# A change to a kernel

A Trainium2 kernel in Tile for eight cores. Each change is traced through the code before it is run; then its result is given, and at the end why.

## The inputs

From the reference program:

~~~python
D_MODEL = 1024
BATCH = 1
SEQ = 256
DEPTH = 2
CHUNK = 64
N_MIXERS = 2
N_SSM_LAYERS = (DEPTH + N_MIXERS - 1) // N_MIXERS
N_ATTN_LAYERS = DEPTH // N_MIXERS
SSM_GROUP = 16
SSM_GROUPS = D_MODEL // SSM_GROUP
SSM_STATE = 64
DT_MIN = 1e-3
DT_MAX = 1e-1
DIFF_HEAD_DIM = 64
DIFF_HEADS = D_MODEL // (2 * DIFF_HEAD_DIM)
V_HEAD_DIM = 2 * DIFF_HEAD_DIM
ROPE_THETA = 10000.0
Q_BLOCK = 128
N_EXPERT_GROUPS = 4
EXPERTS_PER_GROUP = 8
TOP_K = 2
D_EXPERT = D_MODEL // 4
EPS = 1e-6
kernel_name = "hybrid_s5_diffattn_hiermoe_stream"
_drawn_inputs = setup_float32
def setup_float32(seed: int = 0) -> dict:
    key = jax.random.key(0)
    ks = jax.random.split(key, 32)
    f32 = jnp.float32
    def nrm(k, shape, scale):
        return jax.random.normal(k, shape, f32) * scale
    NA, NB, L = N_SSM_LAYERS, N_ATTN_LAYERS, DEPTH
    G, P, HG = SSM_GROUPS, SSM_STATE, SSM_GROUP
    NG, NE, F = N_EXPERT_GROUPS, EXPERTS_PER_GROUP, D_EXPERT
    D = D_MODEL
    n_idx = jnp.arange(P, dtype=f32)
    return {
        'x': nrm(ks[0], (BATCH, SEQ, D), 1.0),
        'norm_mix_g': 1.0 + nrm(ks[1], (L, D), 0.02),
        'norm_ffn_g': 1.0 + nrm(ks[2], (L, D), 0.02),
        'final_norm_g': 1.0 + nrm(ks[3], (D,), 0.02),
        'ssm_w_in': nrm(ks[4], (NA, D, D), D ** -0.5),
        'ssm_lam_re': -0.5 + nrm(ks[5], (NA, G, P), 0.01),
        'ssm_lam_im': math.pi * n_idx + nrm(ks[6], (NA, G, P), 0.01),
        'ssm_log_dt': jax.random.uniform(ks[7], (NA, G), f32, math.log(DT_MIN), math.log(DT_MAX)),
        'ssm_b_re': nrm(ks[8], (NA, G, P, HG), (0.5 / HG) ** 0.5),
        'ssm_b_im': nrm(ks[9], (NA, G, P, HG), (0.5 / HG) ** 0.5),
        'ssm_c_re': nrm(ks[10], (NA, G, HG, P), (0.5 / P) ** 0.5),
        'ssm_c_im': nrm(ks[11], (NA, G, HG, P), (0.5 / P) ** 0.5),
        'ssm_d': nrm(ks[12], (NA, D), 1.0),
        'ssm_w_glu': nrm(ks[13], (NA, D, 2 * D), D ** -0.5),
        'attn_w_qkv': nrm(ks[14], (NB, D, 3 * D), D ** -0.5),
        'attn_lambda_q1': nrm(ks[15], (NB, DIFF_HEAD_DIM), 0.1),
        'attn_lambda_k1': nrm(ks[16], (NB, DIFF_HEAD_DIM), 0.1),
        'attn_lambda_q2': nrm(ks[17], (NB, DIFF_HEAD_DIM), 0.1),
        'attn_lambda_k2': nrm(ks[18], (NB, DIFF_HEAD_DIM), 0.1),
        'attn_subln_g': 1.0 + nrm(ks[19], (NB, V_HEAD_DIM), 0.02),
        'attn_w_o': nrm(ks[20], (NB, D, D), D ** -0.5),
        'moe_w_router_group': nrm(ks[21], (L, D, NG), D ** -0.5),
        'moe_b_router_group': nrm(ks[22], (L, NG), 0.01),
        'moe_w_router_expert': nrm(ks[23], (L, D, NG, NE), D ** -0.5),
        'moe_b_router_expert': nrm(ks[24], (L, NG, NE), 0.01),
        'moe_w_gate': nrm(ks[25], (L, NG, NE, D, F), D ** -0.5),
        'moe_w_up': nrm(ks[26], (L, NG, NE, D, F), D ** -0.5),
        'moe_w_down': nrm(ks[27], (L, NG, NE, F, D), F ** -0.5),
    }
def setup_float32(seed=0):
    import zlib
    import numpy as np
    out = dict(_drawn_inputs(seed))
    spreads = {}
    factors = {'final_norm_g': 3.013, 'ssm_lam_re': 8.0, 'attn_subln_g': 3.108}
    for name, (base, spread) in spreads.items():
        noise = np.random.default_rng([zlib.crc32(name.encode()), seed]).standard_normal(out[name].shape)
        drawn = base * np.exp(spread * noise) if base else spread * noise
        out[name] = __import__('jax').numpy.asarray(drawn.astype(out[name].dtype))
    for name, factor in factors.items():
        out[name] = (out[name] * factor).astype(out[name].dtype)
    return out
def setup_inputs():
    return {k: jnp.asarray(v).astype(jnp.bfloat16) for k, v in setup_float32(0).items()}
~~~

## The kernel

This version passes the check below. Parts that the changes do not touch are left out, as marked.

~~~python
import math
import numpy as np
import ml_dtypes
from concourse import mybir
import concourse.bass as bass
F32 = mybir.dt.float32
BF = mybir.dt.bfloat16
AF = mybir.ActivationFunctionType
ALU = mybir.AluOpType
AX = mybir.AxisListType
G8 = [list(range(8))]
C8 = ("core_a", "core_b", "hbm")
EPS = 1e-6
# ... lines 14 to 32 left out
def _constants():
    bf = ml_dtypes.bfloat16
    ident = np.eye(128, dtype=np.float32)
# ... lines 36 to 49 left out
def kernel(tc, ins, outs):
# ... lines 51 to 53 left out
    V, A, PE, GP, SP = nc.vector, nc.scalar, nc.tensor, nc.gpsimd, nc.sync
    c1n, f2n = _constants()
    c1d = nc.inline_tensor(c1n, name="constb1")
    f2d = nc.inline_tensor(f2n, name="constf2")
    SYNC = mybir.DependencyInfo(mybir.DependencyClass.Sync, mybir.DependencyReason.DATA)
    H = [slice(0, 128), slice(128, 256)]
    with tc.sbuf_pool(name="sb", bufs=1) as sb, tc.sbuf_pool(name="wk", bufs=2) as wk, \
            tc.sbuf_pool(name="k4", bufs=9) as k4, \
            tc.psum_pool(name="pw", bufs=1) as warmp, tc.manual_schedule():
        cur = [sb]
        def T(name, shape, dt=BF):
            return cur[0].tile(shape, dt, name=name)
        def K4(shape, dt=BF):
            return k4.tile(shape, dt, name="k4", tag="k4")
        def W(n, s, d=F32):
            return wk.tile(s, d, name=n, tag=n)
        psum = [None]
        def P(shape, dt=F32):
            return psum[0].tile(shape, dt, name="ps", tag="b")
        gates = [None]
        def load(dst, src):
            i = SP.dma_start(out=dst, in_=src)
            if gates[0] is not None:
                tc.add_manual_dep(i.ins, gates[0].ins.name, SYNC, reason="load gate")
            return i
        def bc(ap, axis, shape):
# ... lines 80 to 94 stand in the diff
        cre_n = T("cre_n", [128, 2, 64])
        cim_n = T("cim_n", [128, 2, 64])
        w_in = T("w_in", [128, 8, 128])
        xown = T("xown", [128, 2, 128])
        wglu = T("wglu", [128, 8, 2, 128])
        wr = T("wr", [128, 2, 36])
        brg = T("brg", [128, 2, 4])
        bre = T("bre", [128, 2, 32])
        lamv = T("lamv", [128, 4, 64])
# ... lines 104 to 121 stand in the diff
            smalls = []
            def later(dst, src):
                smalls.append((dst, src))
            def some(n):
                for dst, src in smalls[:n]:
                    SP.dma_start(out=dst, in_=src)
                del smalls[:n]
            own = bass.ds(pid * 128, 128)
            later(vecb[:, 0:1], ins["ssm_d"].rearrange("o c -> c o"))
            later(vecb[:, 1:2], ins["norm_mix_g"][1:2, own].rearrange("o c -> c o"))
            later(vecb[:, 2:3], ins["norm_ffn_g"][0:1, own].rearrange("o c -> c o"))
            later(vecb[:, 3:4], ins["norm_ffn_g"][1:2, own].rearrange("o c -> c o"))
            later(vecb[:, 4:5], ins["attn_subln_g"].rearrange("o c -> c o"))
            later(xown[:], xv[:, :, own])
            for l in range(2):
                later(wr[:, l, 0:4], ins["moe_w_router_group"][l, own, :])
                later(wr[:, l, 4:36], ins["moe_w_router_expert"][l, own].rearrange("p g e -> p (g e)"))
            later(brg[:], ins["moe_b_router_group"].rearrange("l g -> (l g)").partition_broadcast(128))
            later(bre[:], ins["moe_b_router_expert"].rearrange("l g e -> (l g e)").partition_broadcast(128))
            for i, n in enumerate(["attn_lambda_q1", "attn_lambda_k1", "attn_lambda_q2", "attn_lambda_k2"]):
                later(lamv[:, i], ins[n][0].partition_broadcast(128))
            later(gfr[:], ins["final_norm_g"][own].partition_broadcast(128))
# ... lines 144 to 169 stand in the diff
            for _ in range(n):
                PE.matmul(wbank[:, 0:256], lhsT=wz[:, 0:128], rhs=wz[:], start=True, stop=True)
        def collective(dsts, n):
            return tc.collective(replica_groups=G8, shared_outs=[d[:] for d in dsts], sems=n)
        def send(cc, i, dst, src, kind="repeat", pat="R p f -> S p R f"):
            inc = cc.remote_dma_broadcast_einops(dst, src, remote_sem=cc.sems[i], **{kind: pat})
            cc.wait_inc(cc.sems[i], inc, acquire=[dst])
        wbank = warmp.tile([128, 512], F32, name="wbank")
# ... lines 178 to 184 stand in the diff
        sublf = T("sublf", [128, 1], F32)
        lamp = T("lamp", [128, 2, 64], F32); lams = T("lams", [128, 2], F32); nlam = T("nlam", [128, 1], F32)
        with tc.psum_pool(name="ps1", bufs=3) as p1, tc.psum_pool(name="pss", bufs=1) as pss, \
                tc.sbuf_pool(name="s1", bufs=1) as s1:
            psum[0] = p1
            cur[0] = s1
            BX = T("BX", [128, 2, 8, 4, 2, 16]); CX = T("CX", [128, 2, 8, 4, 2, 16])
            KT = T("KT", [128, 8, 128]); CTm = T("CTm", [128, 2, 4, 2, 16]); r8 = T("r8", [128, 2, 4, 32], F32)
            V.memset(r8[:], 0.0)
            V.memset(CTm[:], 0.0)
            V.memset(BX[:], 0.0)
            GP.memset(CX[:], 0.0)
            GP.memset(KT[:], 0.0)
# ... lines 198 to 211 stand in the diff
            V.tensor_tensor(rp[:], bc(al[:], 2, [128, 4, 9]), bc(steps[:, 0:9], 1, [128, 4, 9]), ALU.mult)
            A.activation(out=rp[:], in_=rp[:], func=AF.Exp)
            ph = T("ph", [128, 2, 4, 41], F32); phk = T("phk", [128, 2, 4, 41], F32)
            V.tensor_tensor(ph[:, 0], bc(th[:], 2, [128, 4, 41]), bc(steps, 1, [128, 4, 41]), ALU.mult)
            V.tensor_scalar(ph[:, 1], ph[:, 0], 0.25, None, ALU.add)
            V.tensor_scalar(phk[:], ph[:], MAGIC, MAGIC, ALU.add, ALU.subtract)
# ... lines 218 to 240 stand in the diff
                A.copy(CTc[s], ptc[s].rearrange("p c (i q h) -> p c i q h", i=4, q=2)[:, :, :, q])
# ... lines 242 to 247 stand in the diff
                pt = P([128, 8, 128], BF)
                for m in range(8):
                    PE.transpose(pt[:, m], BX[:, c, m].rearrange("p i q h -> p (i q h)"), ident)
                return pt
            V.tensor_tensor(xa[:, 0], powm(pw, 0, 0), bc(bre_n[:], 1, S8), ALU.mult)
            V.tensor_tensor(xa[:, 1], powm(pw, 1, 0), bc(bim_n[:], 1, S8), ALU.mult)
            for q in range(2):
# ... lines 255 to 331 stand in the diff
                        PE.matmul(S_ps[:, i, c * 32:c * 32 + 32], lhsT=BT[s, c, 7 - j], rhs=uh[s, :, j], start=(j == 0), stop=(j == 7), tile_position=(32 * i, 0))
# ... lines 333 to 338 stand in the diff
            V.tensor_tensor(mB[:, 1], SC[:, 0], rs2[:, 1], ALU.mult)
            V.tensor_tensor(v2[:], mA[:], mB[:], ALU.add)
            V.tensor_tensor_scan(out=z2[:].rearrange("p c i n -> p (c i n)"), data0=r8[:].rearrange("p c i n -> p (c i n)"),
                                 data1=v2[:].rearrange("p c i n -> p (c i n)"), initial=0.0, op0=ALU.mult, op1=ALU.add)
# ... lines 343 to 346 left out
            V.tensor_tensor(Sr[:], nA[:], nB[:], ALU.add)
            pk = P([128, 8, 32])
            for i in range(4):
                for m in range(8):
                    for c in range(2):
                        PE.matmul(pk[32 * i:32 * i + 32, m], lhsT=BX[:, c, m, i].rearrange("p q h -> p (q h)"), rhs=CTm[:, c, i].rearrange("p q h -> p (q h)"),
                                  start=(c == 0), stop=(c == 1), tile_position=(0, 32 * i))
# ... lines 354 to 366 stand in the diff
            for m in range(8):
                PE.matmul(py[:, :, m:8], lhsT=KT[:, m], rhs=uh[:, :, 0:8 - m], start=False, stop=False)
            for c in range(2):
                for i in range(4):
                    for j in range(8):
# ... lines 372 to 388 stand in the diff
                if pl is None:
                    pl = P([128, 2, 64])
                PE.matmul(pl[:, h, 0:1], lhsT=sq[:], rhs=onef[:], start=True, stop=True)
                if l is not None:
                    PE.matmul(pl[:, h, 1:37], lhsT=xo32[:, H[h]], rhs=wrg[:, l], start=True, stop=True)
                return pl
            def send_partials(cc, i, p, pl):
                V.tensor_copy(p.lp[:], pl[:, :, 0:p.n])
                send(cc, i, p.lall[:].rearrange("p r a n -> p r (a n)"), p.lp[:].rearrange("p a n -> p (a n)"))
            def rstd(nm, lall, n):
# ... lines 399 to 406 stand in the diff
                for a in range(2):
                    mi = PE.matmul(pb[:, H[a]], lhsT=rt[:, a:a + 1].to_broadcast([128, 128]), rhs=identf[:], start=True, stop=True)
                return pb, mi
            class Pub:
                pass
            def publication(nm, n):
                p = Pub()
                p.nm, p.n = nm, n
                p.hT = K4([128, 8, 256])
                p.lall = sb.tile([128, 8, 2, n], F32, name=f"lall{nm}")
                p.lp = T(f"lp{nm}", [128, 2, n], F32)
                p.xb = T(f"xb{nm}", [128, 2, 128])
                return p
# ... lines 420 to 446 stand in the diff
                hid = [None] * 4
                pgu = [None] * 4
                def gu(e):
                    pg = P([128, 2, 256]); pu_ = P([128, 2, 256])
                    first = None
                    for hs in (H if e == 0 else [slice(0, 256)]):
                        for s, pp in enumerate((pg, pu_)):
                            for f in range(2):
                                for k in range(8):
                                    mi = PE.matmul(pp[:, f, hs], lhsT=wgu[l][e][:, s, k, f * 128:(f + 1) * 128], rhs=hT[:, k, hs], start=(k == 0), stop=(k == 7))
# ... lines 457 to 459 left out
                gates[0] = gu(0)
                after_first()
                lsum, rt = rstd(f"m{l}", pub.lall, 37)
                gu(1)
                pb, _ = bcast_rt(rt)
# ... lines 465 to 528 left out
                def act_comb(e):
                    hid[e] = T(f"hid{l}_{e}", [128, 2, 256])
                    V.tensor_tensor(hid[e][:], sub[e][:], bc(cbs[:, e], 1, [128, 2, 256]), ALU.mult)
# ... lines 532 to 543 left out
                act_gate(3)
                act_up(3)
                act_comb(3)
                return hid
# ... lines 548 to 553 stand in the diff
                    load(wqkv[:, :, s], qv[:, :, s, bass.ds(pid * 128, 128)])
# ... lines 555 to 560 stand in the diff
                V.tensor_tensor(lamp[:, 1], lamv[:, 2], lamv[:, 3], ALU.mult)
                V.tensor_reduce(out=lams[:], in_=lamp[:], axis=AX.X, op=ALU.add)
                A.activation(out=lams[:], in_=lams[:], func=AF.Exp)
                V.scalar_tensor_tensor(out=nlam[:], in0=lams[:, 1:2], scalar=-LAMBDA_INIT, in1=lams[:, 0:1], op0=ALU.add, op1=ALU.subtract)
            hid = moe(0, pm0, loads_m0, lambda_full)
            def sum_slots(rv):
                ps = P([128, 128])
                for r in range(8):
                    PE.matmul(ps[:], lhsT=ident, rhs=rv[:, r], start=(r == 0), stop=(r == 7))
                return ps
            def evac(pd):
                part = W("part", [128, 8, 128], BF)
                A.copy(part[:, 0:4], pd[0][:])
                V.tensor_copy(part[:, 4:8], pd[1][:])
# ... lines 575 to 580 stand in the diff
                if h == 0:
                    pqk[0] = P([128, 2, 256]); pv[0] = P([128, 2, 128])
                for s in range(2):
                    for k in range(8):
                        mi = PE.matmul(pqk[0][:, s, H[h]], lhsT=wqkv[:, k, s], rhs=pa.hT[:, k, H[h]], start=(k == 0), stop=(k == 7))
                for k in range(8):
                    mi = PE.matmul(pv[0][:, h], lhsT=pa.hT[:, k, H[h]], rhs=wqkv[:, k, 2], start=(k == 0), stop=(k == 7))
                return mi
            def down_t(h, es, pd):
                for e in es:
                    for d in range(8):
                        for f in range(2):
                            PE.matmul(pd[d // 4][:, d % 4], lhsT=wdn[0][:, e, f, d * 128:(d + 1) * 128], rhs=hid[e][:, f, H[h]],
# ... lines 594 to 601 stand in the diff
                down_t(0, range(4), pds[0])
# ... lines 603 to 624 stand in the diff
            vs = T("vs", [128, 2, 128])
            qkb = T("qkb", [128, 2, 256])
            A.copy(qkb[:], pqk[0][:])
            for a in range(2):
                A.activation(out=vs[:, a], in_=pv[0][:, a], func=AF.Copy, scale=rt[:, a:a + 1])
            pqp = P([128, 2, 256])
            PE.matmul(pqp[:].rearrange("p a t -> p (a t)"), lhsT=perm, rhs=qkb[:].rearrange("p a t -> p (a t)"), start=True, stop=True)
            r1 = T("r1", [128, 2, 256]); r2 = T("r2", [128, 2, 256]); qk = T("qk", [128, 2, 256])
            V.tensor_tensor(r1[:], pqk[0][:], bc(rc[:, 0], 1, [128, 2, 256]), ALU.mult)
            V.tensor_tensor(r2[:], pqp[:], bc(rc[:, 1], 1, [128, 2, 256]), ALU.mult)
            V.tensor_tensor(qk[:], r1[:], r2[:], ALU.add)
# ... lines 636 to 638 left out
            for a in range(2):
                nk = (a + 1) * 128
                for c in range(2):
                    cs = slice(c * 64, c * 64 + 64)
# ... lines 643 to 645 left out
            for a in range(2):
# ... lines 647 to 649 left out
                for c in range(2):
                    A.activation(out=ex[:, a, c, 0:nk], in_=psc[a, c][:, 0:nk], func=AF.Exp, scale=1.0, bias=mx[:, a, c:c + 1], accum_out=sm[:, a, c:c + 1])
            os_ = T("os", [128, 2], F32)
            o32 = T("o32", [128, 2, 128], F32)
            for a in range(2):
                nk = (a + 1) * 128
                V.reciprocal(sm[:, a], sm[:, a])
                V.tensor_tensor(sm[:, a, 1:2], sm[:, a, 1:2], nlam[:], ALU.mult)
                ptt = P([128, 2, 2, 128], BF)
                for c in range(2):
                    for b in range(a + 1):
                        PE.transpose(ptt[:, c, b], ex[:, a, c, H[b]], ident)
                exT = T(f"exT{a}", [128, 2, 2, 128])
                V.tensor_copy(exT[:, :, 0:a + 1], ptt[:, :, 0:a + 1])
                po = P([128, 2, 128])
                for c in range(2):
                    for b in range(a + 1):
                        PE.matmul(po[:, c], lhsT=exT[:, c, b], rhs=vs[:, b], start=(b == 0), stop=(b == a))
# ... lines 668 to 680 stand in the diff
                    V.tensor_scalar(on[:, a], o32[:, a], os_[:, a:a + 1], None, ALU.mult)
                    PE.transpose(poT[:, a], on[:, a], ident)
                    V.tensor_scalar(oT[:, a], poT[:, a], sublf[:, 0:1], None, ALU.mult)
                    send(cc, a, oall[:, :, H[a]], oT[:, a])
                pm = P([128, 256])
# ... lines 686 to 693 stand in the diff
                    pl = partials(x3, 1, h, pl)
# ... lines 695 to 701 stand in the diff
            for a in range(2):
                px = P([128, 128])
                PE.matmul(px[:], lhsT=x3[:, H[a]], rhs=identf[:], start=True, stop=True)
                A.copy(x3r[:, a], px[:])
            rvs = [T(f"rv1_{h}", [128, 8, 128]) for h in range(2)]
            rr = [T(f"rr{h}", [128, 8, 65], F32) for h in range(2)]
            x4 = T("x4", [128, 2, 128], F32)
            pay = T("pay", [128, 2, 65], F32)
            rf = T("rf", [128, 2], F32)
# ... lines 711 to 719 stand in the diff
                    part = W("part", [128, 8, 128], BF)
# ... lines 721 to 737 stand in the diff
                    (SP if h == 0 else A).dma_start(out=ov[:, h], in_=res[:, h].rearrange("p r d -> p (r d)"))
~~~

## The check

Each version is built for the chip and then run in the instruction-level simulator with its race detector on. The run must end, and the outputs must be finite and agree with the reference within bounds. A version can fail by a data race, a semaphore race, a deadlock, NaN or inf, wrong values, a read of memory that it has not written, or a refusal by the build. The simulator fills memory that was never written with NaN and refuses most reads of bytes that still belong to an earlier tile. Tile gives a tile its slot at its first write; tiles of one tag take their slots in the order in which the code first writes them, while other ready work may be reordered; a deadlock over slots is found when the kernel is built.

## Change 1, to the kernel above

~~~diff
--- before.py
+++ after.py
@@ -80,15 +80,14 @@
             return ap.unsqueeze(axis).to_broadcast(shape)
         epst = T("epst", [128, 1], F32); onef = T("onef", [128, 1], F32); warm1 = T("warm1", [128, 1], F32)
         V.memset(epst[:], EPS)
-        V.memset(onef[:], 1.0)
-        A.activation(out=warm1[:], in_=epst[:], func=AF.Exp)
+        V.memset(onef[:], 1.0 / 1024)
         x_sb = K4([128, 2, 1024])
         xv = ins["x"][0].rearrange("(a p) d -> p a d", p=128)
         c1t = T("c1t", [128, 425])
         lre_t = T("lre_t", [128, 4])
         lim_t = T("lim_t", [128, 4])
         ldt = T("ldt", [128, 4])
-        rows = T("rows", [8, 128])
+        gn0 = T("gn0", [128, 8])
         vecb = T("vecb", [128, 5])
         bre_n = T("bre_n", [128, 4, 16])
         bim_n = T("bim_n", [128, 4, 16])
@@ -104,18 +103,19 @@
         f2t = T("f2t", [128, 512], F32)
         gfr = T("gfr", [128, 128])
         with nc.allow_non_contiguous_dma(reason="small parameters"):
+            dtv = ins["ssm_log_dt"].rearrange("o (i q) -> q (o i)", q=2)
+            SP.dma_start(out=ldt[0:64, :], in_=dtv[0:1, :].to_broadcast([64, 4]))
+            A.dma_start(out=c1t[:], in_=c1d[:, :])
+            SP.dma_start(out=ldt[64:128, :], in_=dtv[1:2, :].to_broadcast([64, 4]))
+            A.dma_start(out=lim_t[:], in_=ins["ssm_lam_im"][0].rearrange("(i q) p -> (q p) i", q=2))
             SP.dma_start(out=lre_t[:], in_=ins["ssm_lam_re"][0].rearrange("(i q) p -> (q p) i", q=2))
-            A.dma_start(out=lim_t[:], in_=ins["ssm_lam_im"][0].rearrange("(i q) p -> (q p) i", q=2))
-            dtv = ins["ssm_log_dt"].rearrange("o (i q) -> q (o i)", q=2)
-            for q in range(2):
-                GP.dma_start(out=ldt[q * 64:(q + 1) * 64, :], in_=dtv[q:q + 1, :].to_broadcast([64, 4]))
-            A.dma_start(out=c1t[:], in_=c1d[:, :])
-            load(w_in[:], ins["ssm_w_in"][0].rearrange("(k p) c -> p k c", p=128))
+            A.activation(out=warm1[:], in_=epst[:], func=AF.Exp)
             load(x_sb[:, 0], xv[:, 0])
             load(x_sb[:, 1], xv[:, 1])
-            GP.dma_start(out=rows[:], in_=ins["norm_mix_g"][0:1].rearrange("l (k p) -> (l k) p", p=128))
-            A.dma_start(out=bre_n[:], in_=ins["ssm_b_re"][0].rearrange("(i q) p h -> (q p) i h", q=2))
-            A.dma_start(out=bim_n[:], in_=ins["ssm_b_im"][0].rearrange("(i q) p h -> (q p) i h", q=2))
+            GP.dma_start(out=bre_n[:], in_=ins["ssm_b_re"][0].rearrange("(i q) p h -> (q p) i h", q=2))
+            GP.dma_start(out=bim_n[:], in_=ins["ssm_b_im"][0].rearrange("(i q) p h -> (q p) i h", q=2))
+            GP.dma_start(out=gn0[:], in_=ins["norm_mix_g"][0].rearrange("(p k) -> p k", p=128))
+            load(w_in[:], ins["ssm_w_in"][0].rearrange("(p k) c -> p k c", p=128))
             for t, n in ((cre_n, "ssm_c_re"), (cim_n, "ssm_c_im")):
                 for q in range(2):
                     SP.dma_start(out=t[:, q], in_=ins[n][0].rearrange("g h p -> (g h) p"))
@@ -144,26 +144,29 @@
             gluv = ins["ssm_w_glu"][0].rearrange("(k p) (s c) -> p k s c", p=128, s=2)
             for s in range(2):
                 load(wglu[:, :, s], gluv[:, :, s, own])
-                some(3)
+                some(5)
         ident, steps = c1t[:, 0:128], c1t[:, 128:169]
         perm, amask = c1t[:, 169:297], c1t[:, 297:425]
         rcos, rsin = f2t[:, 0:256], f2t[:, 256:512]
         wgu = [[None] * 4, [None] * 4]
         wdn = [None, None]
-        def load_gu(l, e):
+        def load_gu(l, e, parts=(0, 1)):
             slot = (4 * l + e) % 6
-            wgu[l][e] = sb.tile([128, 2, 8, 256], BF, name=f"wgu{slot}", tag=f"wgu{slot}")
-            load(wgu[l][e][:, 0], ins["moe_w_gate"][l, 0, e].rearrange("(k p) f -> p k f", p=128))
-            load(wgu[l][e][:, 1], ins["moe_w_up"][l, 0, e].rearrange("(k p) f -> p k f", p=128))
+            if wgu[l][e] is None:
+                wgu[l][e] = sb.tile([128, 2, 8, 256], BF, name=f"wgu{slot}", tag=f"wgu{slot}")
+            for s in parts:
+                load(wgu[l][e][:, s], ins[("moe_w_gate", "moe_w_up")[s]][l, 0, e].rearrange("(k p) f -> p k f", p=128))
         def load_dn(l, es):
             if wdn[l] is None:
                 wdn[l] = sb.tile([128, 4, 2, 1024], BF, name="wdn", tag="wdn")
             for e in es:
                 load(wdn[l][:, e], ins["moe_w_down"][l, 0, e].rearrange("(f p) d -> p f d", p=128))
         with nc.allow_non_contiguous_dma(reason="small parameters"):
-            for e in range(3):
-                load_gu(0, e)
-                some(4)
+            load_gu(0, 0)
+            some(4)
+            load_gu(0, 1)
+            some(99)
+            load_gu(0, 2, (0,))
         wz = T("wz", [128, 256])
         GP.memset(wz[:], 0.0)
         def warm(n):
@@ -178,7 +181,8 @@
         identf = T("identf", [128, 128], F32)
         gT = T("gT", [128, 256])
         xo = T("xo0", [128, 256], F32)
-        prm = T("prm", [128, 8], F32)
+        xog = T("xog", [128, 256], F32)
+        gh0 = T("gh0", [128, 1], F32)
         vec = T("vec", [128, 5], F32)
         dskf, gown = vec[:, 0:1], vec[:, 1:4]
         wrg = T("wrg", [128, 2, 36], F32)
@@ -198,14 +202,8 @@
             GP.tensor_copy(identf[:], ident)
             dt_ = T("dt_", [128, 4], F32); al = T("al", [128, 4], F32); th = T("th", [128, 4], F32)
             den = T("den", [128, 4], F32); t4 = T("t4", [128, 4], F32); cr = T("cr", [128, 4], F32); ci = T("ci", [128, 4], F32)
-            warm(12)
-            pr_ = P([128, 8], BF)
-            PE.transpose(pr_[:], rows[:], ident[0:8, 0:8])
-            warm(8)
+            warm(10)
             A.activation(out=dt_[:], in_=ldt[:], func=AF.Exp)
-            A.copy(prm[:], pr_[:])
-            w_in_g = T("w_in_g", [128, 8, 128])
-            GP.tensor_tensor(w_in_g[:], w_in[:], bc(prm[:], 2, [128, 8, 128]), ALU.mult)
             V.tensor_tensor(al[:], lre_t[:], dt_[:], ALU.mult)
             V.scalar_tensor_tensor(out=th[:], in0=lim_t[:], scalar=1.0 / (2 * math.pi), in1=dt_[:], op0=ALU.mult, op1=ALU.mult)
             rp = T("rp", [128, 4, 9], F32)
@@ -218,23 +216,31 @@
             V.tensor_tensor(ph[:], ph[:], phk[:], ALU.subtract)
             sn = T("sn", [128, 2, 4, 41], F32)
             A.activation(out=sn[:], in_=ph[:], func=AF.Sin, scale=2 * math.pi * (1 - 1e-6))
-            A.activation(out=warm1[:], in_=epst[:], func=AF.Sqrt)
             V.tensor_tensor(den[:], lre_t[:], lre_t[:], ALU.mult)
             V.tensor_tensor(t4[:], lim_t[:], lim_t[:], ALU.mult)
             V.tensor_tensor(den[:], den[:], t4[:], ALU.add)
             V.reciprocal(den[:], den[:])
+            w_in_g = T("w_in_g", [128, 8, 128])
+            GP.tensor_tensor(w_in_g[:], w_in[:], bc(gn0[:], 2, [128, 8, 128]), ALU.mult)
             S8 = [128, 8, 4, 16]
             def powm(t, c, m0):
                 return t[:, c, :, m0:m0 + 8].rearrange("p i m -> p m i").unsqueeze(3).to_broadcast(S8)
+            S_ps = pss.tile([128, 4, 512], F32, name="S_ps")
+            pu, gram, prb = S_ps[:, 0, 128:384], S_ps[:, 1, 128:384], S_ps[:, 2, 128:384]
             hT0 = K4([128, 8, 256])
+            ptc = None
             for a in range(2):
                 pt = P([128, 8, 128], BF)
                 for k in range(8):
-                    PE.transpose(pt[:, k], x_sb[:, a, k * 128:(k + 1) * 128], ident)
+                    PE.transpose(pt[:, k], x_sb[:, a].rearrange("p (d k) -> p k d", k=8)[:, k], ident)
                 A.copy(hT0[:, :, H[a]], pt[:])
-            ptc = P([128, 2, 128])
-            for c, cn in enumerate((cre_n, cim_n)):
-                PE.matmul(ptc[:, c], lhsT=cn[:].rearrange("p q s -> p (q s)"), rhs=ident, start=True, stop=True)
+            for a in range(2):
+                for k in range(8):
+                    PE.matmul(gram[:, H[a]], lhsT=hT0[:, k, H[a]], rhs=hT0[:, k, H[a]], start=(k == 0), stop=(k == 7))
+                if a == 0:
+                    ptc = P([128, 2, 128])
+                    for c, cn in enumerate((cre_n, cim_n)):
+                        PE.matmul(ptc[:, c], lhsT=cn[:].rearrange("p q s -> p (q s)"), rhs=ident, start=True, stop=True)
             CTc = T("CTc", [128, 2, 4, 16], F32)
             for q in range(2):
                 s = slice(q * 64, q * 64 + 64)
@@ -242,6 +248,17 @@
             pw = T("pw", [128, 2, 4, 9], F32); npw = T("npw", [128, 2, 4, 9], F32)
             V.tensor_tensor(pw[:, 0], rp[:], sn[:, 1, :, 0:9], ALU.mult)
             V.tensor_tensor(pw[:, 1], rp[:], sn[:, 0, :, 0:9], ALU.mult)
+            nre = T("nre", [128, 4], F32)
+            nim = pw[:, 1, :, 1]
+            GP.tensor_scalar(nre[:], pw[:, 0, :, 1], -1.0, None, ALU.add)
+            GP.tensor_tensor(cr[:], nre[:], lre_t[:], ALU.mult)
+            GP.tensor_tensor(t4[:], nim, lim_t[:], ALU.mult)
+            GP.tensor_tensor(cr[:], cr[:], t4[:], ALU.add)
+            GP.tensor_tensor(cr[:], cr[:], den[:], ALU.mult)
+            GP.tensor_tensor(ci[:], nim, lre_t[:], ALU.mult)
+            GP.tensor_tensor(t4[:], nre[:], lim_t[:], ALU.mult)
+            GP.tensor_tensor(ci[:], ci[:], t4[:], ALU.subtract)
+            GP.tensor_tensor(ci[:], ci[:], den[:], ALU.mult)
             xa = K4([128, 2, 8, 4, 16]); xb = K4([128, 2, 8, 4, 16])
             BT = T("BT", [128, 2, 8, 128])
             def bt_transposes(c):
@@ -255,77 +272,63 @@
                 s = slice(q * 64, q * 64 + 64)
                 V.tensor_tensor(BX[s, 0, :, :, q], xa[s, 0], xa[s, 1], ALU.subtract)
             pt0 = bt_transposes(0)
-            ub = P([128, 2, 256])
-            for a in range(2):
-                for k in range(8):
-                    PE.matmul(ub[:, 1, H[a]], lhsT=hT0[:, k, H[a]], rhs=hT0[:, k, H[a]], start=(k == 0), stop=(k == 7))
             V.tensor_tensor(xb[:, 0], powm(pw, 0, 0), bc(bim_n[:], 1, S8), ALU.mult)
             junk = T("junk", [128, 128])
             ss0 = T("ss0", [128, 2], F32); rs0 = T("rs0", [128, 2], F32)
             for a in range(2):
-                V.scalar_tensor_tensor(out=junk[:], in0=ub[:, 1, H[a]], scalar=1.0, in1=ident, op0=ALU.mult, op1=ALU.mult, accum_out=ss0[:, a:a + 1])
-            A.activation(out=rs0[:], in_=ss0[:], func=AF.Sqrt, scale=1.0 / 1024, bias=epst[:])
+                V.scalar_tensor_tensor(out=junk[:], in0=gram[:, H[a]], scalar=1.0 / 1024, in1=ident, op0=ALU.mult, op1=ALU.mult, accum_out=ss0[:, a:a + 1])
+            GP.tensor_scalar(rs0[:], ss0[:], EPS, -0.5, ALU.add, ALU.pow)
+            A.copy(BT[:, 0], pt0[:])
+            for k in range(8):
+                PE.matmul(pu, lhsT=w_in_g[:, k], rhs=hT0[:, k], start=(k == 0), stop=(k == 7))
+            for a in range(2):
+                PE.matmul(prb[:, H[a]], lhsT=rs0[:, a:a + 1].to_broadcast([128, 128]), rhs=identf[:], start=True, stop=True)
+            rb0 = T("rb0", [128, 256], F32)
+            A.copy(rb0[:], prb)
             V.tensor_tensor(xb[:, 1], powm(pw, 1, 0), bc(bre_n[:], 1, S8), ALU.mult)
-            V.reciprocal(rs0[:], rs0[:])
-            for k in range(8):
-                PE.matmul(ub[:, 0], lhsT=w_in_g[:, k], rhs=hT0[:, k], start=(k == 0), stop=(k == 7))
             for q in range(2):
                 s = slice(q * 64, q * 64 + 64)
                 V.tensor_tensor(BX[s, 1, :, :, q], xb[s, 0], xb[s, 1], ALU.add)
             pt1 = bt_transposes(1)
-            prb = P([128, 256])
-            for a in range(2):
-                PE.matmul(prb[:, H[a]], lhsT=rs0[:, a:a + 1].to_broadcast([128, 128]), rhs=identf[:], start=True, stop=True)
-            rb0 = T("rb0", [128, 256], F32)
-            A.copy(rb0[:], prb[:])
-            V.tensor_copy(BT[:, 0], pt0[:])
-            V.tensor_copy(BT[:, 1], pt1[:])
-            u32 = T("u32", [128, 256], F32); uh = T("uh", [128, 32, 8]); ul = T("ul", [128, 256])
-            uhf = uh[:].rearrange("p n j -> p (n j)")
-            pu = ub[:, 0]
-            V.tensor_tensor(uhf, pu, rb0[:], ALU.mult)
-            V.tensor_tensor(u32[:], pu, rb0[:], ALU.mult)
-            nre = T("nre", [128, 4], F32)
-            nim = pw[:, 1, :, 1]
-            GP.tensor_scalar(nre[:], pw[:, 0, :, 1], -1.0, None, ALU.add)
-            GP.tensor_tensor(cr[:], nre[:], lre_t[:], ALU.mult)
-            GP.tensor_tensor(t4[:], nim, lim_t[:], ALU.mult)
-            GP.tensor_tensor(cr[:], cr[:], t4[:], ALU.add)
-            GP.tensor_tensor(cr[:], cr[:], den[:], ALU.mult)
-            GP.tensor_tensor(ci[:], nim, lre_t[:], ALU.mult)
-            GP.tensor_tensor(t4[:], nre[:], lim_t[:], ALU.mult)
-            GP.tensor_tensor(ci[:], ci[:], t4[:], ALU.subtract)
-            GP.tensor_tensor(ci[:], ci[:], den[:], ALU.mult)
-            ct4 = T("ct4", [128, 4, 4, 16], F32); CTt = T("CTt", [128, 2, 4, 16], F32)
-            crb, cib = bc(cr[:], 2, [128, 4, 16]), bc(ci[:], 2, [128, 4, 16])
-            GP.tensor_tensor(ct4[:, 0], CTc[:, 0], crb, ALU.mult)
-            GP.tensor_tensor(ct4[:, 1], CTc[:, 1], cib, ALU.mult)
-            GP.tensor_tensor(ct4[:, 2], CTc[:, 1], crb, ALU.mult)
-            GP.tensor_tensor(ct4[:, 3], CTc[:, 0], cib, ALU.mult)
-            GP.tensor_tensor(CTt[:, 0], ct4[:, 0], ct4[:, 1], ALU.subtract)
-            GP.tensor_tensor(CTt[:, 1], ct4[:, 2], ct4[:, 3], ALU.add)
             rsn, rcs = sn[:, 0, :, 9:41], sn[:, 1, :, 9:41]
             rs2 = T("rs2", [128, 2, 4, 32], F32)
             A.activation(out=npw[:], in_=pw[:], func=AF.Copy, scale=-1.0)
             A.copy(rs2[:, 0], rsn)
             A.activation(out=rs2[:, 1], in_=rsn, func=AF.Copy, scale=-1.0)
-            for c in range(2):
-                A.copy(r8[:, c, :, 1:32], rp[:, :, 8:9].to_broadcast([128, 4, 31]))
+            u32 = T("u32", [128, 256], F32); uh = T("uh", [128, 32, 8]); ul = T("ul", [128, 256])
+            uhf = uh[:].rearrange("p n j -> p (n j)")
+            V.tensor_tensor(uhf, pu, rb0[:], ALU.mult)
+            V.tensor_copy(BT[:, 1, 4:8], pt1[:, 4:8])
+            A.copy(BT[:, 1, 0:4], pt1[:, 0:4])
+            V.tensor_tensor(u32[:], pu, rb0[:], ALU.mult)
+            ct4 = T("ct4", [128, 4, 4, 16], F32); CTt = T("CTt", [128, 2, 4, 16], F32)
+            crb, cib = bc(cr[:], 2, [128, 4, 16]), bc(ci[:], 2, [128, 4, 16])
+            GP.tensor_tensor(ct4[:, 0], CTc[:, 0], crb, ALU.mult)
+            GP.tensor_tensor(ct4[:, 1], CTc[:, 1], cib, ALU.mult)
+            GP.tensor_tensor(CTt[:, 0], ct4[:, 0], ct4[:, 1], ALU.subtract)
+            GP.tensor_tensor(ct4[:, 2], CTc[:, 1], crb, ALU.mult)
+            GP.tensor_tensor(ct4[:, 3], CTc[:, 0], cib, ALU.mult)
+            GP.tensor_tensor(CTt[:, 1], ct4[:, 2], ct4[:, 3], ALU.add)
             for c in range(2):
                 for q in range(2):
                     s = slice(q * 64, q * 64 + 64)
                     A.activation(out=CTm[s, c, :, q], in_=CTt[s, c], func=AF.Copy, scale=1.0 if c == 0 else -1.0)
+            for c in range(2):
+                A.copy(r8[:, c, :, 1:32], rp[:, :, 8:9].to_broadcast([128, 4, 31]))
             diagD = T("diagD", [128, 128])
             A.copy(vec[:], vecb[:])
             A.activation(out=diagD[:], in_=ident, func=AF.Copy, scale=dskf)
             ya = K4([128, 2, 8, 4, 16]); yb = K4([128, 2, 8, 4, 16])
+            V.tensor_tensor(ya[:, 1], powm(pw, 1, 1), bc(CTt[:, 1], 1, S8), ALU.mult)
             GP.tensor_tensor(ya[:, 0], powm(pw, 0, 1), bc(CTt[:, 0], 1, S8), ALU.mult)
-            V.tensor_tensor(ya[:, 1], powm(pw, 1, 1), bc(CTt[:, 1], 1, S8), ALU.mult)
             GP.tensor_tensor(yb[:, 0], powm(npw, 0, 1), bc(CTt[:, 1], 1, S8), ALU.mult)
             GP.tensor_tensor(yb[:, 1], powm(npw, 1, 1), bc(CTt[:, 0], 1, S8), ALU.mult)
             GP.tensor_tensor(ul[:], u32[:], uhf, ALU.subtract)
-            S_ps = pss.tile([128, 4, 512], F32, name="S_ps")
-            for i in range(4):
+            def cx(c, y2):
+                for q in range(2):
+                    s = slice(q * 64, q * 64 + 64)
+                    V.tensor_tensor(CX[s, c, :, :, q], y2[s, 0], y2[s, 1], ALU.subtract if c == 0 else ALU.add)
+            for i in (3, 2, 1, 0):
                 s = slice(32 * i, 32 * i + 32)
                 for c in range(2):
                     for j in range(8):
@@ -333,6 +336,7 @@
             SC = S_ps[:, :, 0:64].rearrange("p i (c n) -> p c i n", c=2)
             S2 = [128, 2, 4, 32]
             rc2 = bc(rcs, 1, S2)
+            cx(0, ya)
             mA = T("mA", S2, F32); mB = T("mB", S2, F32); v2 = T("v2", S2, F32); z2 = T("z2", S2, F32)
             V.tensor_tensor(mA[:], SC, rc2, ALU.mult)
             V.tensor_tensor(mB[:, 0], SC[:, 1], rs2[:, 0], ALU.mult)
@@ -354,13 +358,10 @@
             for i in range(4):
                 s = slice(32 * i, 32 * i + 32)
                 A.copy(KT[s, :, s], pk[s])
-            for c, y2 in ((0, ya), (1, yb)):
-                for q in range(2):
-                    s = slice(q * 64, q * 64 + 64)
-                    V.tensor_tensor(CX[s, c, :, :, q], y2[s, 0], y2[s, 1], ALU.subtract if c == 0 else ALU.add)
+            cx(1, yb)
             for l in range(2):
                 GP.tensor_scalar(wrg[:, l], wr[:, l], gown[:, 1 + l:2 + l], None, ALU.mult)
-            warm(8)
+            warm(4)
             py = P([128, 32, 8])
             pyf = py[:].rearrange("p n j -> p (n j)")
             PE.matmul(pyf, lhsT=diagD[:], rhs=uhf, start=True, stop=False)
@@ -372,17 +373,18 @@
                         PE.matmul(py[32 * i:32 * i + 32, 1:32, j], lhsT=CX[:, c, j, i].rearrange("p q h -> p (q h)"), rhs=Sr[:, c, i, 0:31],
                                   start=False, stop=False, tile_position=(0, 32 * i))
             PE.matmul(pyf, lhsT=diagD[:], rhs=ul[:], start=False, stop=True)
-            A.activation(out=gT[:], in_=pyf, func=AF.Gelu_apprx_tanh)
+            for h in range(2):
+                A.activation(out=gT[:, H[h]], in_=pyf[:, H[h]], func=AF.Gelu_apprx_tanh)
+            pt = P([128, 256], BF)
+            for a in range(2):
+                PE.transpose(pt[:, H[a]], xown[:, a], ident)
             warm(10)
-            pt = P([128, 256], BF)
-            for a in range(2):
-                PE.transpose(pt[:, H[a]], xown[:, a], ident)
             V.tensor_copy(xo[:], pt[:])
+            V.tensor_scalar(xog[:], xo[:], gown[:, 1:2], None, ALU.mult)
+            V.tensor_scalar(gh0[:], gown[:, 1:2], 0.5, None, ALU.mult)
         with tc.psum_pool(name="ps2", bufs=7) as p2, tc.sbuf_pool(name="s2", bufs=1) as s2:
             psum[0] = p2
             cur[0] = s2
-            def half_out(nm, xo32, xb_, gcol, th):
-                V.tensor_scalar(xb_[:, th], xo32[:, H[th]], gown[:, gcol:gcol + 1], None, ALU.mult)
             def partials(xo32, l, h, pl):
                 sq = W("sqo", [128, 128])
                 A.activation(out=sq[:], in_=xo32[:, H[h]], func=AF.Square)
@@ -399,8 +401,7 @@
                 lsum = T(f"lsum{nm}", [128, 2, n], F32)
                 V.tensor_reduce(out=lsum[:].rearrange("p a n -> p (a n)"), in_=lall[:].rearrange("p r a n -> p (a n) r"), axis=AX.X, op=ALU.add)
                 rt = T(f"rt{nm}", [128, 2], F32)
-                A.activation(out=rt[:], in_=lsum[:, :, 0], func=AF.Sqrt, scale=1.0 / 1024, bias=epst[:])
-                V.reciprocal(rt[:], rt[:])
+                GP.tensor_scalar(rt[:], lsum[:, :, 0], EPS, -0.5, ALU.add, ALU.pow)
                 return lsum, rt
             def bcast_rt(rt):
                 pb = P([128, 256])
@@ -420,27 +421,25 @@
             gall = K4([128, 8, 256])
             pm0 = publication("m0", 37)
             x1 = T("x1", [128, 256], F32)
-            with collective([gall, pm0.hT, pm0.lall], 4) as cc:
-                send(cc, 0, gall[:], gT[:])
+            with collective([gall, pm0.hT, pm0.lall], 5) as cc:
+                for h in range(2):
+                    send(cc, 3 + h, gall[:, :, H[h]], gT[:, H[h]])
                 pvl = P([128, 256]); pgt = P([128, 256])
                 tg = T("tg", [128, 256], F32); tv = T("tv", [128, 256], F32)
                 for h in range(2):
                     for k in range(8):
-                        mmi = PE.matmul(pgt[:, H[h]], lhsT=wglu[:, k, 1], rhs=gall[:, k, H[h]], start=(k == 0), stop=(k == 7))
-                        if k == 0 and h == 0:
-                            gates[0] = mmi
+                        PE.matmul(pgt[:, H[h]], lhsT=wglu[:, k, 1], rhs=gall[:, k, H[h]], start=(k == 0), stop=(k == 7))
                     for k in range(8):
                         PE.matmul(pvl[:, H[h]], lhsT=wglu[:, k, 0], rhs=gall[:, k, H[h]], start=(k == 0), stop=(k == 7))
                     A.activation(out=tg[:, H[h]], in_=pgt[:, H[h]], func=AF.Tanh, scale=0.5)
                     V.scalar_tensor_tensor(out=tv[:, H[h]], in0=tg[:, H[h]], scalar=1.0, in1=pvl[:, H[h]], op0=ALU.add, op1=ALU.mult)
+                    V.scalar_tensor_tensor(out=pm0.xb[:, h], in0=tv[:, H[h]], scalar=gh0[:], in1=xog[:, H[h]], op0=ALU.mult, op1=ALU.add)
                     V.scalar_tensor_tensor(out=x1[:, H[h]], in0=tv[:, H[h]], scalar=0.5, in1=xo[:, H[h]], op0=ALU.mult, op1=ALU.add)
-                    half_out("m0", x1, pm0.xb, 1, h)
-                    send(cc, 1 + h, pm0.hT[:, :, H[h]], pm0.xb[:, h])
-                load_gu(0, 3)
+                    send(cc, h, pm0.hT[:, :, H[h]], pm0.xb[:, h])
                 pl = None
                 for h in range(2):
                     pl = partials(x1, 0, h, pl)
-                send_partials(cc, 3, pm0, pl)
+                send_partials(cc, 2, pm0, pl)
                 warm(6)
             def moe(l, pub, after_first, extra=lambda: None):
                 hT = pub.hT
@@ -548,6 +547,8 @@
             wqkv = sb.tile([128, 8, 3, 128], BF, name="wqkv")
             w_o = sb.tile([128, 8, 128], BF, name="w_o")
             def loads_m0():
+                load_gu(0, 2, (1,))
+                load_gu(0, 3)
                 load_dn(0, range(4))
                 qv = ins["attn_w_qkv"][0].rearrange("(k p) (s c) -> p k s c", p=128, s=3)
                 for s in range(3):
@@ -555,6 +556,7 @@
                 load(f2t[:], f2d[:, :])
                 load(w_o[:], ins["attn_w_o"][0].rearrange("(k p) c -> p k c", p=128))
                 load_gu(1, 0)
+                load_gu(1, 1)
             def lambda_full():
                 V.tensor_scalar(sublf[:], vec[:, 4:5], 1.0 - LAMBDA_INIT, None, ALU.mult)
                 V.tensor_tensor(lamp[:, 0], lamv[:, 0], lamv[:, 1], ALU.mult)
@@ -575,6 +577,8 @@
                 return part
             pa = publication("a", 1)
             x2 = T("x2", [128, 256], F32)
+            x1g = T("x1g", [128, 256], F32)
+            GP.tensor_scalar(x1g[:], x1[:], gown[:, 0:1], None, ALU.mult)
             rvs = [T(f"rv0_{h}", [128, 8, 128]) for h in range(2)]
             pqk = [None]; pv = [None]
             def qkv_half(h):
@@ -594,8 +598,8 @@
                                       start=(e == 0 and f == 0 and d % 4 == 0), stop=(e == 3 and f == 1 and d % 4 == 3), skip_group_check=True)
             def x2_half(cc, h):
                 ps = sum_slots(rvs[h])
+                V.scalar_tensor_tensor(out=pa.xb[:, h], in0=ps[:], scalar=gown[:, 0:1], in1=x1g[:, H[h]], op0=ALU.mult, op1=ALU.add)
                 V.tensor_tensor(x2[:, H[h]], ps[:], x1[:, H[h]], ALU.add)
-                half_out("a", x2, pa.xb, 0, h)
                 send(cc, 2 + h, pa.hT[:, :, H[h]], pa.xb[:, h])
             with collective(rvs + [pa.hT, pa.lall], 5) as cc:
                 pds = [[P([128, 4, 128]) for _ in range(2)] for _ in range(2)]
@@ -603,22 +607,21 @@
                 part = evac(pds[0])
                 send(cc, 0, rvs[0][:], part[:], "rearrange", "R p S f -> S p R f")
                 down_t(1, range(3), pds[1])
+                x2_half(cc, 0)
                 down_t(1, [3], pds[1])
                 part = evac(pds[1])
                 send(cc, 1, rvs[1][:], part[:], "rearrange", "R p S f -> S p R f")
-                x2_half(cc, 0)
+                pl = partials(x2, None, 0, None)
                 qkv_half(0)
                 x2_half(cc, 1)
-                pl = None
-                for h in range(2):
-                    pl = partials(x2, None, h, pl)
+                pl = partials(x2, None, 1, pl)
                 send_partials(cc, 4, pa, pl)
                 warm(8)
                 qkv_half(1)
             _, rt = rstd("a", pa.lall, 1)
             pb, gates[0] = bcast_rt(rt)
-            load_gu(1, 1)
             load_gu(1, 2)
+            load_gu(1, 3)
             rc = T("rc", [128, 2, 256], F32)
             V.tensor_tensor(rc[:, 0], rcos, pb[:], ALU.mult)
             V.tensor_tensor(rc[:, 1], rsin, pb[:], ALU.mult)
@@ -668,13 +671,14 @@
                 oc = T(f"oc{a}", [128, 128], F32)
                 A.activation(out=oc[:], in_=po[:, 0], func=AF.Copy, scale=sm[:, a, 0:1])
                 V.scalar_tensor_tensor(out=o32[:, a], in0=po[:, 1], scalar=sm[:, a, 1:2], in1=oc[:], op0=ALU.mult, op1=ALU.add)
-                A.activation(out=oc[:], in_=o32[:, a], func=AF.Square, accum_out=os_[:, a:a + 1])
-            A.activation(out=os_[:], in_=os_[:], func=AF.Sqrt, scale=1.0 / 128, bias=epst[:])
-            V.reciprocal(os_[:], os_[:])
+                A.activation(out=oc[:], in_=o32[:, a], func=AF.Square, scale=128 ** -0.5, accum_out=os_[:, a:a + 1])
+            GP.tensor_scalar(os_[:], os_[:], EPS, -0.5, ALU.add, ALU.pow)
             on = T("on", [128, 2, 128])
             oall = K4([128, 8, 256])
             pm1 = publication("m1", 37)
             x3 = T("x3", [128, 256], F32)
+            x2g = T("x2g", [128, 256], F32)
+            GP.tensor_scalar(x2g[:], x2[:], gown[:, 2:3], None, ALU.mult)
             with collective([oall, pm1.hT, pm1.lall], 5) as cc:
                 poT = P([128, 2, 128], BF)
                 for a in range(2):
@@ -686,8 +690,8 @@
                 for h in range(2):
                     for k in range(8):
                         PE.matmul(pm[:, H[h]], lhsT=w_o[:, k], rhs=oall[:, k, H[h]], start=(k == 0), stop=(k == 7))
+                    V.scalar_tensor_tensor(out=pm1.xb[:, h], in0=pm[:, H[h]], scalar=gown[:, 2:3], in1=x2g[:, H[h]], op0=ALU.mult, op1=ALU.add)
                     V.tensor_tensor(x3[:, H[h]], pm[:, H[h]], x2[:, H[h]], ALU.add)
-                    half_out("m1", x3, pm1.xb, 2, h)
                     send(cc, 2 + h, pm1.hT[:, :, H[h]], pm1.xb[:, h])
                 pl = None
                 for h in range(2):
@@ -695,7 +699,6 @@
                 send_partials(cc, 4, pm1, pl)
                 warm(8)
             def loads_m1():
-                load_gu(1, 3)
                 load_dn(1, range(4))
             hid = moe(1, pm1, loads_m1)
             x3r = T("x3r", [128, 2, 128], F32)
@@ -711,9 +714,18 @@
             res = K4([128, 2, 8, 128])
             ov = out[0].rearrange("(a p) d -> p a d", p=128)
             with collective(rvs + rr, 4) as cc:
+                def final_half(h):
+                    ps = sum_slots(rvs[h])
+                    V.tensor_tensor(x4[:, h], ps[:], x3r[:, h], ALU.add)
+                    sq = W("sqf", [128, 128])
+                    A.activation(out=sq[:], in_=x4[:, h], func=AF.Square, scale=1.0 / 32, accum_out=pay[:, h, 64:65])
+                    V.tensor_tensor(pay[:, h, 0:64].bitcast(BF), x4[:, h], gfr[:], ALU.mult)
+                    send(cc, 2 + h, rr[h][:], pay[:, h])
                 for h in range(2):
                     pd = [P([128, 512]) for _ in range(2)]
                     for e in range(4):
+                        if h == 1 and e == 3:
+                            final_half(0)
                         for f in range(2):
                             for dh in range(2):
                                 PE.matmul(pd[dh][:], lhsT=hid[e][:, f, H[h]], rhs=wdn[1][:, e, f, dh * 512:(dh + 1) * 512], start=(e == 0 and f == 0), stop=(e == 3 and f == 1))
@@ -721,17 +733,10 @@
                     A.copy(part[:, 0:4], pd[0][:].rearrange("p (s c) -> p s c", s=4))
                     V.tensor_copy(part[:, 4:8], pd[1][:].rearrange("p (s c) -> p s c", s=4))
                     send(cc, h, rvs[h][:], part[:], "rearrange", "R p S f -> S p R f")
-                for h in range(2):
-                    ps = sum_slots(rvs[h])
-                    V.tensor_tensor(x4[:, h], ps[:], x3r[:, h], ALU.add)
-                    sq = W("sqf", [128, 128])
-                    A.activation(out=sq[:], in_=x4[:, h], func=AF.Square, accum_out=pay[:, h, 64:65])
-                    V.tensor_tensor(pay[:, h, 0:64].bitcast(BF), x4[:, h], gfr[:], ALU.mult)
-                    send(cc, 2 + h, rr[h][:], pay[:, h])
+                final_half(1)
                 for h in range(2):
                     V.tensor_reduce(out=rf[:, h:h + 1], in_=rr[h][:, :, 64], axis=AX.X, op=ALU.add)
-                    A.activation(out=rf[:, h:h + 1], in_=rf[:, h:h + 1], func=AF.Sqrt, scale=1.0 / 1024, bias=epst[:])
-                    V.reciprocal(rf[:, h:h + 1], rf[:, h:h + 1])
+                    GP.tensor_scalar(rf[:, h:h + 1], rf[:, h:h + 1], EPS, -0.5, ALU.add, ALU.pow)
                     rv = rr[h][:, :, 0:64].bitcast(BF)
                     V.tensor_scalar(res[:, h, 0:5], rv[:, 0:5], rf[:, h:h + 1], None, ALU.mult)
                     A.activation(out=res[:, h, 5:8], in_=rv[:, 5:8], func=AF.Copy, scale=rf[:, h:h + 1])
~~~

### Trace

1. Hunks in order.
 - `onef` becomes 1/1024. `rows` becomes `gn0`. The first DMAs are reordered; `w_in` is loaded as `(p k)`.
 - `some` counts change; `load_gu` gains `parts`. Expert 2 loads in halves, and (0,2)'s second half and (0,3) move to `loads_m0`.
 - `prm` goes; `xog` and `gh0` come. The `pr_` transpose is removed.
 - `S_ps` is written earlier; `pu`, `gram` and `prb` are columns 128:384 of its banks 0, 1, 2. `ub` and the old `prb` tile go.
 - cr/ci arithmetic moves up. `BT` evacuation is split between A and V. The S loop runs 3,2,1,0. `cx` is split.
 - Gelu and the `gall` send are halved (sems 3, 4). Sqrt+reciprocal becomes a GP `pow`.
 - `xb` for m0, a and m1 comes from fused operations with `xog`, `x1g`, `x2g`.
 - `x2_half(0)`, `partials` and `final_half(0)` move earlier. `load_gu(1,*)` moves.

2. Channel order of the first product. `w_in[p,k]` now holds row 8p+k, and `gn0[p,k]` element 8p+k. The transpose input `rearrange("p (d k) -> p k d", k=8)[:, k]` takes column 8d+k, so partition d of `hT0[:, k]` is channel 8d+k. For k=0, d=127 all three name 1016; for k=7, d=127 all name 1023. The contraction pairs equal channels, and `gram` sums over all channels in any order. Consistent.

3. Normalisation scales.
 - Layer 0: `scalar=1.0 / 1024` puts the mean in `ss0`, then (mean+EPS)^-0.5.
 - `rstd`: `onef` supplies the 1/1024 in `pl[:, h, 0:1]`, the eight-rank reduce adds the shares, and `rt` drops its own scale.
 - Attention: Square with scale 128^-0.5 gives a sum divided by 128.
 - Final: (1/32)^2 = 1/1024.
 The printed uses of `onef` are only in `partials`. All GP operands here (`ss0`, `lsum`, `os_`, `rf`) are SBUF fp32, so GP does not touch PSUM. The Trainium skill does not say anything against `pow` on this engine; no printed line shows a refusal.

4. PSUM space in phase 1. `p1` has 3 banks, `S_ps` is 4 × 512 × 4 B = 4 banks, `wbank` one: 8. Tag "b" is first written in the order pt, pt, ptc, pt0, pt1, pk, py, pt. `pt0` needs the first pt, freed by `A.copy(hT0...)`; `pt1` needs the second pt; `pk` needs `ptc`, freed by the `CTc` copies; `py` needs `pt0`, freed by `A.copy(BT[:, 0], pt0[:])`; the last pt needs `pt1`, freed by the V and A copies. Every reader precedes the next writer in its queue. No cycle there.

5. Could an accumulation in `S_ps` lose its partial sum? Under the Trainium skill's page "PSUM — Partial Sum Buffer", a `first_mm` clears bits of the whole bank but leaves the data.
 - Bank 1: `gram[:, H[0]]` ends with k=7 before `gram[:, H[1]]` starts; `ptc`, in between, is another bank.
 - Bank 0: `pu` runs k=0..7 with nothing else in bank 0.
 - Bank 2: two single-matmul groups.
 - S loop: for each i, c=0 runs j=0..7, then c=1, in bank i columns 0:64. Starting c=1 clears bits only after c=0 is complete.
 No partial sum is hit.

6. Could S matmuls collide with readers of those banks? The S products need `uh`, written by V from `pu` and `rb0`. `rb0` is A's read of bank 2, so i=2 follows it. V's `gram` reads precede `rs0`, hence `rb0`, hence `uh`, so i=1 is safe. Bank 0 is different: `V.tensor_tensor(u32[:], pu, rb0[:], ALU.mult)` comes after `uh` and still reads bank 0 while PE may be ready. S for i=0 writes columns 0:64, not 128:384, so byte overlap would not order it. But `pu` is a slice of the same tile, and the scheduler orders any two engines in one bank of one tensor. i=0 waits for `u32`; the loop order 3,2,1,0 makes that wait cheap. Row tiles: each i writes its own bank, so two row tiles never share one, and the earlier full-array writes are complete through `uh`. Closed.

7. `V.tensor_copy(BT[:, 1, 4:8], pt1[:, 4:8])` and `A.copy(BT[:, 1, 0:4], pt1[:, 0:4])` read one 2 KiB bank on two engines. The PSUM page counts read against read as a collision. Both name `pt1`, so the same per-bank ordering puts A behind V. It costs time, not correctness.

8. Queue cycle in phase 1? PE: transposes, gram, ptc, pt0, `pu`, `prb`, pt1. `prb` needs GP's `rs0`; GP first needs `w_in_g` (DMAs), then cr/ci, needing `pw`, `den`, `t4` from V operations before `ss0`. V's `ss0` needs gram, already ahead on PE. V's `uhf` needs `rb0`, from A after `prb`. A's `BT[:, 0]` copy needs only `pt0`. Then V's `cx(0, ya)` waits for GP's `ya[:, 0]`, which needs `CTt`, `pw`; GP's later work needs nothing from V after `cx(0)` up to `yb` and `ul`, and `ul` reads `u32`, before it on V. PE's S loop does not wait for `cx`. No cycle.

9. Smalls and `vec`. The list is 5+1+4+2+4+1 = 17; `some(99)` empties it whatever was issued before. `vec` is copied from `vecb` before `xog` and `gh0`, and gown columns 0, 1, 2 are mix 1, ffn 0, ffn 1, matching a, m0, m1. For m0, tv·0.5g + xo·g = g·x1. `x1g` and `x2g` give g·(ps+x1) and g·(pm+x2). Each has one PSUM tensor input. Correct.

10. Weight loads. (0,0), (0,1) and half of (0,2) load early; the rest is in `after_first()`, after `gu(0)` and before expert 2. The gate is a matmul of `gu(0)`, needing only (0,0) and `hT`, so SP cannot wait on itself. Slots: (1,0)→4, (1,1)→5 are unused; (1,2)→0 and (1,3)→1 are rewritten after moe 0's products on slots 0 and 1 are issued. All four are loaded before `moe(1, ...)`.

11. Collectives. m0 sends on 3, 4, 0, 1, 2 with n=5; a uses 0, 2, 1, 3, 4; final uses 0, 2, 1, 3 with n=4. One increment source per semaphore, each waited by its own `acquire`. Is there a cross-core deadlock when `x2_half(0)` precedes `send` 1? It waits only for `rvs[0]`, which every core sends first. `final_half(0)` likewise needs only send 0.

12. Tag "b" in a (7 banks): pds 4, ps, pl, pqk, then pv and the second ps take banks freed by `evac(pds[0])`. In the final phase, the two pd tiles of h=1 stay open beside ps in another bank. Both fit, and `pl` is read only after both halves.

13. SBUF growth is about 3 KiB (`xog`, `x1g`, `x2g`, less `rows`); the total cannot be formed here.

14. Weighing. No fault was met. The riskiest new access is S for i=0 in bank 0 against V's `u32` read, closed by `pu` being a slice of `S_ps` with same-bank ordering. The remaining doubt lies in GP `pow` and unseen lines. The forecast is a pass.

Verdict before the run: it passes the check (chance of passing: 80 in 100).

### Result

The version was refused by the build.

~~~text
AssertionError: tensor_scalar on nc.gpsimd: op0=add and op1=pow must each be one of bypass, add, subtract, mult, max, min, is_equal, is_gt, is_ge, is_le, is_lt, the Pool engine's TENSOR_SCALAR op set (neuron-cc: NCC_IXCG966 "Instruction engine check failed (Pool)"; a bit-vector op pair is a Vector-engine-only form there, NCC_IBIR766). not_equal and the bit-vector ops run on nc.vector.tensor_scalar; divide, pow, mod and abs_max on neither engine's tensor_scalar
~~~

## Trying a fix

The message refuses op0=add with op1=pow in a Pool `tensor_scalar`: pow is outside that engine's listed set, and the message adds that neither engine's `tensor_scalar` takes it. Step 3 of the trace took the form as accepted. Change 1 wrote `EPS, -0.5, ALU.add, ALU.pow` on GP at four printed places: `rs0` in phase 1, `rt` in `rstd`, `os_` in attention, and `rf` in the final loop. The first of them already stops the build, and the other three have the same slip. Moving them to V would not help. A repair must supply (mean + EPS)^-0.5 from accepted forms. A Sqrt activation with bias `epst` followed by V.reciprocal does so, as before the change. Its scale must now be 1.0, because `ss0`, `onef` and both Square scales already contain the divisions by 1024 and 128.

~~~diff
--- before.py
+++ after.py
@@ -278,5 +278,6 @@
             for a in range(2):
                 V.scalar_tensor_tensor(out=junk[:], in0=gram[:, H[a]], scalar=1.0 / 1024, in1=ident, op0=ALU.mult, op1=ALU.mult, accum_out=ss0[:, a:a + 1])
-            GP.tensor_scalar(rs0[:], ss0[:], EPS, -0.5, ALU.add, ALU.pow)
+            A.activation(out=rs0[:], in_=ss0[:], func=AF.Sqrt, scale=1.0, bias=epst[:])
+            V.reciprocal(rs0[:], rs0[:])
             A.copy(BT[:, 0], pt0[:])
             for k in range(8):
@@ -402,5 +403,6 @@
                 V.tensor_reduce(out=lsum[:].rearrange("p a n -> p (a n)"), in_=lall[:].rearrange("p r a n -> p (a n) r"), axis=AX.X, op=ALU.add)
                 rt = T(f"rt{nm}", [128, 2], F32)
-                GP.tensor_scalar(rt[:], lsum[:, :, 0], EPS, -0.5, ALU.add, ALU.pow)
+                A.activation(out=rt[:], in_=lsum[:, :, 0], func=AF.Sqrt, scale=1.0, bias=epst[:])
+                V.reciprocal(rt[:], rt[:])
                 return lsum, rt
             def bcast_rt(rt):
@@ -673,5 +675,6 @@
                 V.scalar_tensor_tensor(out=o32[:, a], in0=po[:, 1], scalar=sm[:, a, 1:2], in1=oc[:], op0=ALU.mult, op1=ALU.add)
                 A.activation(out=oc[:], in_=o32[:, a], func=AF.Square, scale=128 ** -0.5, accum_out=os_[:, a:a + 1])
-            GP.tensor_scalar(os_[:], os_[:], EPS, -0.5, ALU.add, ALU.pow)
+            A.activation(out=os_[:], in_=os_[:], func=AF.Sqrt, scale=1.0, bias=epst[:])
+            V.reciprocal(os_[:], os_[:])
             on = T("on", [128, 2, 128])
             oall = K4([128, 8, 256])
@@ -737,5 +740,6 @@
                 for h in range(2):
                     V.tensor_reduce(out=rf[:, h:h + 1], in_=rr[h][:, :, 64], axis=AX.X, op=ALU.add)
-                    GP.tensor_scalar(rf[:, h:h + 1], rf[:, h:h + 1], EPS, -0.5, ALU.add, ALU.pow)
+                    A.activation(out=rf[:, h:h + 1], in_=rf[:, h:h + 1], func=AF.Sqrt, scale=1.0, bias=epst[:])
+                    V.reciprocal(rf[:, h:h + 1], rf[:, h:h + 1])
                     rv = rr[h][:, :, 0:64].bitcast(BF)
                     V.tensor_scalar(res[:, h, 0:5], rv[:, 0:5], rf[:, h:h + 1], None, ALU.mult)
~~~

No pow remains in the printed lines, and both replacement instructions were in the passing kernel. The pre-scaled sums keep each mean divided once. In phase 1, A waits for `ss0` and V for A; `gram` and the `CTc` copies are already ahead, so no cycle arises. No tile is added. The refusal ended the build early, so slot order, PSUM use and the moved sends remain untested; that is the main risk, and a pass is likelier than not. Chance of passing: 77 in 100.

The patched version passed the check.

The run confirms that the build accepts the Sqrt and reciprocal pair at all four sites and that the outputs agree within bounds; the patched version was not run on a chip. The patch cures the fault. It gives up part of the change: the four inverse roots return from the Pool engine to A and V, while the rescaled means stay. The printed code shows no other `pow`.

## Why change 1 failed

The rule comes from the builder's check of the Pool engine's `tensor_scalar`: op0 and op1 are each tested against that instruction's own op set. A legal first op does not carry an illegal second one, and the message bases this refusal on the two ops alone, naming no operand's memory or dtype.

The kernel before the change took each root with `A.activation(..., func=AF.Sqrt, ...)` and `V.reciprocal`, so none of the four sites asked the Pool for a power.

On a chip. The build refuses this version, so no program exists and nothing reaches a chip.

The trace in hindsight. Step 3 went wrong. It recounted the scales correctly, then took the absence of a printed objection as permission for `pow`. Operand memory and dtype were checked, but not the legality of the op on this engine in this instruction form.

The printed code gave a reason for doubt. Every printed GP arithmetic line before the change uses only add, subtract or mult. Each of the four new lines replaced a Sqrt activation and a reciprocal, so `pow` in the op1 slot had no printed precedent. The Trainium skill's page "ScalarE: Activation LUTs" also names VectorE's reciprocal with a Sqrt ACTIVATE as the route to an inverse root. The patched version uses the same two instructions in the opposite order, Sqrt first, as the passing kernel did. The refusal itself comes from the message. Step 14 named GP `pow` as a remaining doubt, yet ranked the bank 0 read above it.

Step 11 is also wrong to speak of one increment source per semaphore: in a push all eight senders add 2 to a receiver's count.

To carry over. When a change writes a Pool `tensor_scalar`, whatever it replaces, check op0 and op1 each against that engine's op set for that instruction. By the message, neither the Pool's nor VectorE's `tensor_scalar` takes `pow`, while the Sqrt activation and reciprocal, with the scale adjusted to the new means, passed here.
